# A change to a kernel

A Trainium2 kernel in raw Bass. Each change is traced through the code before it is run; then its result is given, and at the end why.

## The inputs

From the reference program:

~~~python
D_MODEL = 1024
BATCH = 1
SEQ = 256
DEPTH = 1
D_MIX = D_MODEL
D_POOL = D_MIX // 2
D_ATTN = D_MIX - D_POOL
POOL_WINDOWS = (2, 4, 8, 16)
N_POOL_GROUPS = len(POOL_WINDOWS)
POOL_GROUP_DIM = D_POOL // N_POOL_GROUPS
HEAD_DIM = 64
N_HEADS = D_ATTN // HEAD_DIM
DILATION_PAIRS = ((128, 1), (512, 4), (2048, 16))
Q_BLOCK = 128
D_PROJ_IN = D_POOL + 3 * D_ATTN
D_FF = 2816
N_MOD = 9
EPS = 1e-6
DEPTH_2 = 2
N_MIXERS = 2
N_HEADS_2 = D_MODEL // HEAD_DIM
MIX_WIDTH = N_HEADS_2 * HEAD_DIM
N_KV_A = max(1, N_HEADS_2 // 8)
N_KV_B = max(1, N_HEADS_2 // 4)
WINDOW = 128
MOBA_BLOCK = 256
MOBA_TOPK = 3
MOBA_Q_CHUNK = 16
ROPE_THETA = 10000.0
NORM_EPS = 1e-5
NEG = -1e30
N_LAYERS_A = (DEPTH_2 + 1) // 2
N_LAYERS_B = DEPTH_2 // 2
IN_A = 2 * MIX_WIDTH + 2 * N_KV_A * HEAD_DIM
IN_B = 2 * MIX_WIDTH + 2 * N_KV_B * HEAD_DIM
_drawn_inputs = setup_inputs
def setup_inputs(seed=0):
    out = dict(first_inputs(seed))
    for name, value in second_inputs(seed + 1).items():
        if name != "x":
            out[name + "_2"] = value
    return out
def setup_inputs(seed=0):
    import zlib
    import numpy as np
    out = dict(_drawn_inputs(seed))
    spreads = {}
    factors = {'b_ada': 2.69,
     'g_ffn1': 7.367,
     'g_mix': 4.872,
     'pool_scale': 5.284,
     'g_ffn2': 7.279,
     'norm_g_2': 8.0,
     'sinks_a_2': 5.317,
     'final_g_2': 2.943}
    for name, (base, spread) in spreads.items():
        noise = np.random.default_rng([zlib.crc32(name.encode()), seed]).standard_normal(out[name].shape)
        drawn = base * np.exp(spread * noise) if base else spread * noise
        out[name] = jnp.asarray(drawn.astype(out[name].dtype))
    for name, factor in factors.items():
        out[name] = (out[name] * factor).astype(out[name].dtype)
    return out
~~~

## The kernel

This version passes the check below. Parts that the changes do not touch are left out, as marked.

~~~python
from contextlib import ExitStack
import numpy as np
import concourse.bass as bass
from concourse import mybir
F32 = mybir.dt.float32
F32R = mybir.dt.float32r
ALU = mybir.AluOpType
ACT = mybir.ActivationFunctionType
AX_X = mybir.AxisListType.X
P = 128
S = 256
D = 1024
# ... lines 13 to 17 left out
NS = 3
# ... lines 19 to 50 left out
    return out
MIX_NORM = {"pool": 1, "window": 4, "causal": 5}
STAT = {4: 3, 5: 4}
def mixer_plan():
    u, p, r, h, g, y, z = 3 * FB, 0, 0, 0, 0, 0, 0
    mods = MOD_START
    plans = {}
    for name in ("pool", "window", "causal"):
        steps = []
# ... lines 60 to 85 stand in the diff
                    y += 1
                else:
# ... lines 88 to 94 stand in the diff
                h += 4
            elif kind == "MOD":
                st["h"] = h
                mods = 22
            elif kind == "TPV":
# ... lines 100 to 109 stand in the diff
            steps.append(st)
        for st, after in zip(steps, steps[1:]):
            st["next"] = after
        if name == "pool":
            u += 3 * FB
        plans[name] = steps
    assert u == 3 * FB + 12 + 3 * FB + 13 + 14
    return plans, u
PLANS, UNITS = mixer_plan()
BY_ROWS = range(20, 32)
ADA_SLOT = {a: 1 if 9 <= a < 20 else a % 2 for a in range(MOD_START, MOD_UNITS)}
ADA_SLOT.update({a: (0, 2, 1)[(a - 20) % 3] for a in BY_ROWS})
# ... lines 122 to 132 left out
RESIDUAL = {1: 0, 2: 1, 3: 2, 5: 3}
def build(nc, x, c, w_ada, b_ada, g_ffn1, w1_gate, w1_up, w1_down, g_mix, w_in, w_pool, pool_scale, w_out,
          g_ffn2, w2_gate, w2_up, w2_down, g_final, norm_g_2, w_in_a_2, sinks_a_2, w_in_b_2, w_out_2,
          final_g_2, shape_consts, out):
    with ExitStack() as ctx:
        def sb(name, shape, dt=F32):
            return ctx.enter_context(nc.sbuf_tensor(name, shape, dt))
        def sem(name):
            return ctx.enter_context(nc.semaphore(name))
        raw = sb("raw", [P, NS, UNIT])
        whi = sb("whi", [P, NS, UNIT], F32R)
        wlo = sb("wlo", [P, NS, UNIT], F32R)
# ... lines 145 to 158 left out
        kraw = sb("kraw", [P, 2, S])
# ... lines 160 to 184 left out
        rcol = sb("rcol", [P, 2])
# ... lines 186 to 192 left out
        acc = [ctx.enter_context(nc.psum_tensor(f"acc{i}", [P, 512], F32)) for i in range(4)]
# ... lines 194 to 223 left out
        landed = [sem(f"landed{s}") for s in range(NS)]
        hi_done = sem("hi_done")
        lo_done = sem("lo_done")
# ... lines 227 to 258 left out
        plain_mm = sem("plain_mm")
        plain_std = sem("plain_std")
        t_done = sem("t_done")
        nhi_done = sem("nhi_done")
        nlo_done = sem("nlo_done")
        silu_done = sem("silu_done")
        hid_done = sem("hid_done")
        hhi_done = sem("hhi_done")
        hlo_done = sem("hlo_done")
        delta = sem("delta")
        job_done = sem("job_done")
        job_out = sem("job_out")
        z_done = sem("z_done")
        rot_done = sem("rot_done")
        rope_done = sem("rope_done")
        kd_done = sem("kd_done")
        pooled = sem("pooled")
        alibi_done = sem("alibi_done")
        sc_done = sem("sc_done")
        sm_read = sem("sm_read")
        nm_done = sem("nm_done")
        ex_done = sem("ex_done")
        p_done = sem("p_done")
        tp_done = sem("tp_done")
# ... lines 283 to 306 left out
        in_w = {"pool": by_chunk(w_in[0]), "window": by_chunk(w_in_a_2[0]), "causal": by_chunk(w_in_b_2[0])}
        out_w = {"pool": by_chunk(w_out[0]), "window": by_chunk(w_out_2[0]), "causal": by_chunk(w_out_2[1])}
        first_col = {"pool": dict(U=0, Q=512, K=1024, V=1536), "window": dict(Q=0, KV=1024, Z=1280),
                     "causal": dict(Q=0, K=1024, V=1280, Z=1536)}
# ... lines 311 to 317 left out
        def head_place(mixer, local):
            kv = {"pool": local // 2, "window": local // 8, "causal": local // 4}[mixer]
            v = {"pool": local, "window": local // 8, "causal": local // 4}[mixer]
            return local % 2, kv, HD * v
        @block.sync
        def _(sp):
            def load_unit(u, view, add=0, reps=None):
                if u >= NS or reps is not None:
                    sp.wait_ge(lo_done, u - NS + 1 + (3 * reps if reps is not None else 0))
                sp.dma_start(raw[:, u % NS, :].rearrange("p (c n) -> p c n", c=view.shape[1]),
                             view).then_inc(landed[u % NS], 16)
# ... lines 329 to 351 left out
            for f in range(2):
# ... lines 353 to 359 left out
                first = f == 0
                if first:
# ... lines 362 to 368 left out
                for start, end in ((1, 4), (4, FB - 1)) if first else ((0, 4), (4, FB - 1)):
                    with sp.Fori(start, end) as j:
# ... lines 371 to 374 left out
                        if first:
                            load_ada(10, reps=j - 1)
                    if end == 4 and first:
                        sp.dma_start(consts[:, P:C_END], shape_consts[:, P:C_END]).then_inc(tables_in, 16)
                        load_ada(20)
                        load_ada(21)
                    elif end == 4:
                        load_ada(34)
                        load_ada(35)
                load_unit(base + 32, down[:, 2 * (FB - 1):2 * FB, :])
                if first:
                    sp.dma_start(wpool[:, :, :], w_pool[0].rearrange("g c d -> c g d")).then_inc(wpool_in, 16)
                    ada_after = {3 * FB: (19,), 3 * FB + 2: (22,), 3 * FB + 3: (23,), 3 * FB + 4: (24, 25), 3 * FB + 5: (26,),
# ... lines 388 to 394 stand in the diff
                            load_unit(st["u"], out_w[name][:, :, n * UC:(n + 1) * UC])
                        else:
                            at = first_col[name][st["kind"]] + n * UC
                            load_unit(st["u"], in_w[name][:, :, at:at + UC])
                        for a in ada_after.get(st["u"], ()):
                            load_ada(a)
                if first:
                    sp.dma_start(fgain[:, :], final_g_2.rearrange("(a n) -> a n", a=1).to_broadcast([P, D])
                                 ).then_inc(late_in, 16)
# ... lines 404 to 410 left out
        def _(pool):
# ... lines 412 to 420 left out
            def add_squares(k):
                for m in range(1, 4):
# ... lines 423 to 425 left out
                    first = sq[:, 0] if m == 1 else std[:, :]
                    nc.gpsimd.tensor_tensor(std[:, :], first, sq[:, m], ALU.add).then_inc(sqs_done, 1)
# ... lines 428 to 463 left out
            for st in PLANS["pool"]:
                if st["kind"] == "U":
                    pool.wait_ge(job_out, st["p"] + 1)
                    pooling(2 * st["i"])
                    pooling(2 * st["i"] + 1)
                elif st["kind"] == "SC":
# ... lines 470 to 483 left out
        def _(act):
            def high(u, reps=None, by=None):
                if u >= UNITS:
                    return
                n = 16 * (u // NS + 1)
                act.wait_ge(landed[u % NS], n + 16 * reps if reps is not None else n)
                nc.scalar.activation(whi[:, u % NS], raw[:, u % NS], ACT.Copy).then_inc(hi_done, 1)
# ... lines 491 to 507 left out
            def input_high(k, chunks=range(DC)):
                for m in chunks:
                    act.wait_ge(res_done, DC * (3 if k == 4 else 5) + m + 1)
                    nc.scalar.activation(nhi[:, m], hT[:, m], ACT.Copy, scale=input_gain(k, m)).then_inc(nhi_done, 1)
# ... lines 512 to 523 left out
            def job(st):
                kind, i, mixer = st["kind"], st["i"], st["mixer"]
                if kind == "Z":
# ... lines 527 to 529 left out
                bank = acc[st["p"] % 2]
                pair = bank[:, :].rearrange("p (b n) -> p b n", b=2)
                if kind == "U":
                    ins = nc.scalar.activation(tmp[:, 2 * i:2 * i + 2, 8:8 + S], pair, ACT.Copy)
                elif kind == "K":
                    to = kd[:, 2 * i:2 * i + 2] if mixer == "pool" else kraw[:, :, :]
                    ins = nc.scalar.activation(to, pair, ACT.Copy)
                elif kind == "V" and mixer == "pool":
                    ins = nc.scalar.activation(vv[:, :, UC * i:UC * (i + 1)], pair, ACT.Copy)
                elif kind == "V":
                    act.wait_ge(rcol_done, 2)
                    for b in range(2):
                        ins = nc.scalar.activation(vv[:, b, UC * i:UC * (i + 1)], pair[:, b], ACT.Copy,
                                                   scale=rcol[:, b:b + 1])
                elif kind == "KV":
                    nc.scalar.activation(kraw[:, 0], bank[:, 0:S], ACT.Copy)
                    deviation(STAT[4])
                    high(st["u"] + NS)
                    act.wait_ge(rcol_done, 1)
                    for b in range(2):
                        ins = nc.scalar.activation(vv[:, b, 0:P], bank[:, S + b * P:S + (b + 1) * P], ACT.Copy,
                                                   scale=rcol[:, b:b + 1])
                elif kind == "Q":
                    ins = nc.scalar.activation(qT[:, :, :] if mixer == "pool" else qraw[:, :, :], pair, ACT.Copy,
                                               scale=SCALE)
                elif kind == "Z":
                    if i:
                        act.wait_ge(og_done, z_pairs[mixer] + 2 * i)
                    ins = nc.scalar.activation(sz[:, :, :], pair, ACT.Tanh, scale=0.5)
                else:
                    if i:
                        act.wait_ge(ylo_done, st["y"])
                    for n in range(2):
                        ch = 48 + 2 * i + n
                        ins = nc.scalar.activation(kraw[:, n], pair[:, n], ACT.Copy, scale=gainT[:, ch:ch + 1])
                ins.then_inc(job_out, 1)
                if kind == "Z" or (kind == "Q" and st["next"]["kind"] == "TPV") or (kind == "V" and st["next"]["kind"] == "SC"):
                    return
                if kind == "W":
                    act.wait_ge(job_out, st["p"] + 1)
                    nc.scalar.activation(yhi[:, 2 * i:2 * i + 2], kraw[:, :, :], ACT.Copy).then_inc(yhi_done, 1)
                elif kind != "KV":
                    high(st["u"] + NS)
                if kind == "K" and mixer == "causal":
                    deviation(STAT[5])
                    load_exp()
            def duplicate(st):
                act.wait_ge(rope_done, st["r"] + 1)
                for half in range(2):
                    for src in range(2):
                        if st["mixer"] == "window":
                            to, of = kd[64 * half:64 * half + 64, src], kraw[64 * src:64 * src + 64, 0]
                        else:
                            to, of = kd[64 * half:64 * half + 64, src::2], kraw[64 * src:64 * src + 64, :]
                        ins = nc.scalar.activation(to, of, ACT.Copy)
                ins.then_inc(kd_done, 1)
                if st["mixer"] == "window":
                    act.wait_ge(plain_mm, 1)
                    nc.scalar.activation(std[:, :], ss_ps, ACT.Sqrt, bias=tiny[:, 0:1], scale=1.0 / D).then_inc(plain_std, 1)
                    load_exp()
            def softmax(st, heads=range(4)):
                for n in heads:
# ... lines 592 to 594 left out
                    if st["mixer"] == "window":
# ... lines 596 to 601 left out
            def probabilities(st, n):
                h = st["h"] + n
                act.wait_ge(tp_done, h + 1)
                nc.scalar.activation(probT[:, h % 2], tp[h % 2][:, 0:SW], ACT.Copy).then_inc(pt_done, 1)
            def outputs(st, early):
                if not early:
# ... lines 608 to 611 left out
                for n in range(2):
                    g = st["g"] + n
                    act.wait_ge(og_done, g + 1)
                    nc.scalar.activation(yhi[:, y_chunk(st, n)], og[:, g % 2], ACT.Copy).then_inc(yhi_done, 1)
            def mixer(name):
                before = None
                for st in PLANS[name]:
                    if st["kind"] == "Q" and st["next"]["kind"] == "TPV":
                        probabilities(st["next"], 0)
                        probabilities(st["next"], 1)
                        if before["kind"] == "SC" and name != "pool":
                            high(before["after"] + NS)
                    if st["kind"] == "Z" or st["kind"] == "V" and st["next"]["kind"] == "SC":
# ... lines 625 to 632 stand in the diff
                            job(before)
                            softmax(st, (2, 3))
                            st["after"] = before["u"]
                            if before["kind"] == "V" or st["next"]["kind"] != "Q":
                                high(before["u"] + NS)
                        else:
                            softmax(st)
                            high(st["late"] + NS)
                    elif st["kind"] == "TPV":
                        early = before["kind"] == "Q"
                        outputs(st, early)
                        if early and name == "pool":
                            st["next"]["late"] = before["u"]
                        elif early:
                            high(before["u"] + NS)
                    elif st["kind"] in ("OUTB", "OUT"):
                        j = st["i"]
                        if name == "causal":
                            act.wait_ge(fin_mm, j + 1)
                        else:
                            k = MIX_NORM[name] + 1
                            act.wait_ge(delta, DC * RESIDUAL[k] + 2 * j + 2)
# ... lines 655 to 660 left out
                        if j < 3 or name == "causal":
                            high(st["u"] + NS)
                    before = st
            def ffn(f):
# ... lines 665 to 672 left out
                def hidden_high(i, reps=None, buf=0):
                    act.wait_ge(hid_done, n0 + i + 1 + (reps if reps is not None else 0))
                    nc.scalar.activation(hid_hi[buf][:, :, :], hidden, ACT.Copy).then_inc(hhi_done, 1)
# ... lines 676 to 738 left out
            mixer("window")
            high(PLANS["causal"][0]["u"] + 2)
            mixer("causal")
# ... lines 742 to 752 left out
        def _(dve):
# ... lines 754 to 758 left out
            def low(u, reps=None):
                if u >= UNITS:
                    return
                dve.wait_ge(hi_done, u + 1 + (3 * reps if reps is not None else 0))
                nc.vector.tensor_tensor(wlo[:, u % NS], raw[:, u % NS], whi[:, u % NS].bitcast(F32),
                                        ALU.subtract).then_inc(lo_done, 1)
            def residual(k, chunks=range(DC)):
                for m in chunks:
                    dve.wait_ge(delta, DC * RESIDUAL[k] + 2 * (m // 2) + 2)
                    bank = acc[m // 2] if k in (1, 3) else out_acc[RESIDUAL[k]][m // 2]
                    upd = bank[:, (m % 2) * S:(m % 2 + 1) * S]
# ... lines 770 to 804 left out
            def token_column(k):
                dve.wait_ge(rcol_sum, k - 3)
                nc.vector.tensor_copy(rcol[:, :], rcol_ps).then_inc(rcol_done, 1)
            def plain_inverse():
                dve.wait_ge(plain_std, 1)
                link(nc.vector.reciprocal(rstd3, std[:, :]))
            def first_output(chunks):
                for m in chunks:
                    nc.vector.scalar_tensor_tensor(out=hT[:, m], in0=hT[:, m], scalar=gainT[:, gain_col[3] + m:gain_col[3] + m + 1],
                                                   in1=rstd3, op0=ALU.mult, op1=ALU.mult).then_inc(res_done, 1)
# ... lines 815 to 823 left out
            def mod_out(a, count=2, reps=None):
                n = 2 * count
                dve.wait_ge(mod_cols, a + count + (reps if reps is not None else 0))
                late = reps is None and 19 <= a
                ps = (mod3_ps if late and 22 <= a < 30 else mod2_ps if late and a < 32 else mod1_ps)[:, 0:n]
# ... lines 829 to 858 left out
                                                   in1=rstd[:, :], op0=ALU.mult, op1=ALU.mult).then_inc(t_done, 1)
                for m in (2 * i, 2 * i + 1):
                    dve.wait_ge(nhi_done, m + 1)
                    nc.vector.scalar_tensor_tensor(out=nlo[:, m], in0=tn[:, m % 4], scalar=norm_shift(0, m),
                                                   in1=nhi[:, m].bitcast(F32), op0=ALU.add,
                                                   op1=ALU.subtract).then_inc(nlo_done, 1)
            def job(st):
                if st["kind"] == "W":
                    dve.wait_ge(yhi_done, st["y"] + 1)
# ... lines 868 to 874 stand in the diff
            def rope(st):
                one = st["mixer"] == "window" and st["kind"] == "ROTK"
                dve.wait_ge(job_out, st["p"] + 1)
                if st["r"]:
                    dve.wait_ge(rope_done, st["r"])
                if one:
                    src, ps = kraw[:, 0], rot_ps[:, 0:S]
                    a, b, to, co, si = rope_c[:, 0], rope_s[:, 0], kraw[:, 0], cos_r, sin_r
                else:
                    src = kraw[:, :, :] if st["kind"] == "ROTK" else qraw[:, :, :]
                    ps = rot_ps[:, :].rearrange("p (b n) -> p b n", b=2)
                    a, b, co, si = rope_c, rope_s, cos2, sin2
                    to = kraw[:, :, :] if st["kind"] == "ROTK" else qT[:, :, :]
                nc.vector.tensor_tensor(a, src, co, ALU.mult).then_inc(dve_step, 1)
                dve.wait_ge(rot_done, st["r"] + 1)
                steps[0] += 1
                link(nc.vector.tensor_tensor(b, ps, si, ALU.mult))
                nc.vector.tensor_tensor(to, a, b, ALU.add).then_inc(rope_done, 1)
            def masked_max(st, n):
# ... lines 894 to 899 left out
                else:
                    at = C_WIN if st["mixer"] == "window" else C_CAUSAL
# ... lines 902 to 908 left out
                if st["mixer"] == "window":
# ... lines 910 to 914 left out
            def divide(st, n):
# ... lines 916 to 918 left out
                if st["mixer"] == "window":
# ... lines 920 to 935 left out
                                                             op0=ALU.mult, op1=ALU.mult)
                    ins.then_inc(og_done, 1)
                    ch = y_chunk(st, n)
                    dve.wait_ge(yhi_done, st["y"] + n + 1)
                    nc.vector.tensor_tensor(ylo[:, ch], og[:, g % 2], yhi[:, ch].bitcast(F32),
                                            ALU.subtract).then_inc(ylo_done, 1)
            def mixer(name):
                before, query = None, None
                for st in PLANS[name]:
# ... lines 945 to 963 stand in the diff
                                scale_z(before)
                            divide(st, 1)
                            masked_max(st, 2)
                            if before["kind"] == "Z":
                                gate(before)
                        else:
                            divide(st, 0)
                            masked_max(st, 2)
                            divide(st, 1)
# ... lines 973 to 985 stand in the diff
                            residual(MIX_NORM[name] + 1, range(2 * st["i"], 2 * st["i"] + 2))
                        if name == "window":
                            input_low(5, 2 * st["i"])
                            input_low(5, 2 * st["i"] + 1)
                        if st["i"] < 3 or name == "causal":
                            low(st["u"] + NS)
                    elif kind == "ROW":
                        copy_late_row(st["i"])
                    elif kind == "MOD":
                        mod_out(st["i"])
                    before = st
# ... lines 997 to 1000 left out
            def gate(st):
                dve.wait_ge(job_out, st["p"] + 1)
                pair = acc[st["p"] % 2][:, :].rearrange("p (b n) -> p b n", b=2)
                nc.vector.scalar_tensor_tensor(out=sz[:, :, :], in0=sz[:, :, :], scalar=1.0, in1=pair, op0=ALU.add,
                                               op1=ALU.mult).then_inc(z_done, 1)
            def ffn(f):
# ... lines 1007 to 1019 left out
                low(base + 3)
                dve.wait_ge(ffn_used, done + 2)
                hidden_product(0)
                low(base + 4)
# ... lines 1024 to 1028 left out
                for start, end in ((0, FB - 2),) if f == 0 else ((0, 2), (2, 6), (6, FB - 2)):
                    with dve.Fori(start, end) as j:
                        u = base + 2
                        low(u + 3, reps=j)
                        dve.wait_ge(ffn_used, 3 * j + (done + 4))
                        hidden_product(1, reps=j)
                        low(u + 4, reps=j)
                        hidden_low(1, reps=j)
                        low(u + 5, reps=j)
# ... lines 1038 to 1049 left out
                low(u + 3)
# ... lines 1051 to 1053 left out
                low(u + 4)
                if f == 0:
                    low(u + 5)
# ... lines 1057 to 1067 left out
                else:
# ... lines 1069 to 1073 left out
                    low(u + 5)
# ... lines 1075 to 1097 left out
            for i in range(4):
                if i:
                    copy_row(2 * i)
                if i == 3:
                    low(0)
# ... lines 1103 to 1105 left out
            low(1)
            low(2)
# ... lines 1108 to 1110 left out
            low(FFN_UNIT[0] + 3 * FB + 2)
# ... lines 1112 to 1116 left out
            low(FFN_UNIT[1] + 2)
            ffn(1)
            low(FFN_UNIT[1] + 3 * FB + 2)
            dve.wait_ge(late_in, 32)
            dve.wait_ge(cols_done, 1)
            mixer("window")
            low(PLANS["causal"][0]["u"] + 2)
            mixer("causal")
# ... lines 1125 to 1135 left out
        def _(pe):
            mm = nc.tensor.matmul
            def split_product(to, stat_hi, stat_lo, mov_hi, mov_lo, first, last):
                mm(to, stat_hi, mov_hi, start=first, stop=False, skip_group_check=True)
                mm(to, stat_hi, mov_lo, start=False, stop=False, skip_group_check=True)
                return mm(to, stat_lo, mov_hi, start=False, stop=last, skip_group_check=True)
            def sum_squares(k, m, first, last=False):
# ... lines 1143 to 1147 left out
                mm(ss_ps, ones[:, :], src, start=first, stop=last).then_inc(ss_done, 1)
# ... lines 1149 to 1188 left out
            def project(bank, slot, k=None, chunks=(0, 1), over=range(DC)):
                hi, lo = rows8(whi, slot), rows8(wlo, slot)
                order = [(m, ch) for m in chunks for ch in range(DC)]
                if k is not None:
                    order = [(m, ch) for ch in over for m in chunks]
                for m, ch in order:
# ... lines 1195 to 1197 left out
                    ins = split_product(bank[:, m * S:(m + 1) * S], hi[:, ch, at], lo[:, ch, at],
                                        nhi[:, ch], nlo[:, ch], ch == 0 and (k is None or m == 0), ch == DC - 1)
                return ins
            def project_rows(bank, slot, col, width, at0):
                hi, lo = rows8(whi, slot), rows8(wlo, slot)
                for b in range(2):
                    for ch in range(DC):
                        tok = slice(b * P, (b + 1) * P)
                        to = bank[:, at0 + b * width:at0 + (b + 1) * width]
                        w = slice(col, col + width)
                        mm(to, nhi[:, ch, tok], hi[:, ch, w], start=(ch == 0), stop=False, skip_group_check=True)
                        mm(to, nhi[:, ch, tok], lo[:, ch, w], start=False, stop=False, skip_group_check=True)
                        ins = mm(to, nlo[:, ch, tok], hi[:, ch, w], start=False, stop=(ch == DC - 1),
                                 skip_group_check=True)
                return ins
            def job(st):
                kind, p = st["kind"], st["p"]
                if p >= 2:
                    pe.wait_ge(job_out, p - 1)
# ... lines 1217 to 1227 stand in the diff
                    pe.wait_ge(wpool_in, 16)
                    for n in range(2):
                        g = 2 * st["i"] + n
                        ins = mm(bank[:, n * S:(n + 1) * S], wpool[:, g], tmp[:, g, 8:8 + S], start=True, stop=True)
                    ins.then_inc(job_done, 1)
                    return
                u = st["u"]
                pe.wait_ge(lo_done, u + 1)
                k = MIX_NORM[st["mixer"]] if st["first"] else None
# ... lines 1237 to 1247 stand in the diff
                elif kind == "Q" and st["next"]["kind"] == "TPV":
                    project(bank, u % NS, chunks=(0,))
                    if st["mixer"] == "pool":
                        pe.wait_ge(macc_done, 29)
                        pe.wait_ge(mod_done, 28)
                    transposes(st["next"], 0)
                    transposes(st["next"], 1)
                    ins = project(bank, u % NS, chunks=(1,))
                elif kind == "Z":
                    if st["mixer"] == "window" and st["i"] == 0:
# ... lines 1258 to 1260 left out
                    project(bank, u % NS, chunks=(0,))
                    scores(st["next"], (0, 1))
                    ins = project(bank, u % NS, chunks=(1,))
                else:
                    ins = project(bank, u % NS, k)
                ins.then_inc(job_done, 1)
                if st["first"] and st["mixer"] != "pool":
                    for n, m in enumerate((None, 4, 5, 6, 7)):
                        sum_squares(STAT[k], m, n == 0, n == 4)
            def token_columns(k):
                pe.wait_ge(rstd_done, k - 3)
                for b in range(2):
                    ins = mm(rcol_ps[:, b:b + 1], rstd[:, b * P:(b + 1) * P], ident[:, 0:1], start=True, stop=True)
                ins.then_inc(rcol_sum, 1)
            def rotate(st):
                pe.wait_ge(job_out, st["p"] + 1)
                if st["r"]:
                    pe.wait_ge(rope_done, st["r"])
                if st["h_before"]:
                    pe.wait_ge(sm_read, st["h_before"])
                if st["kind"] == "ROTK" and st["mixer"] == "window":
                    mm(rot_ps[:, 0:S], rotation, kraw[:, 0], start=True, stop=True).then_inc(rot_done, 1)
                else:
                    src = kraw if st["kind"] == "ROTK" else qraw
                    mm(rot_ps[:, :], rotation, src[:, :, :].rearrange("p b n -> p (b n)"), start=True,
                       stop=True).then_inc(rot_done, 1)
            def scores(st, heads):
                if st["mixer"] == "pool":
                    pe.wait_ge(job_out, st["q"] + 1)
                    pe.wait_ge(mod_done, st["mods"])
                else:
                    pe.wait_ge(rope_done, st["rots"])
                    pe.wait_ge(kd_done, 1 if st["mixer"] == "window" else 2)
# ... lines 1294 to 1310 left out
            def values(st, pair):
# ... lines 1312 to 1315 left out
                if st["mixer"] == "window" and st["local"] == 0:
# ... lines 1317 to 1326 left out
            def attend(st, early):
                if not early:
# ... lines 1329 to 1333 left out
                if st["next"]["kind"] == "ROTQ":
                    rotate(st["next"])
# ... lines 1336 to 1339 left out
            def out_product(st, j, m, chunks, first, last):
                hi, lo = rows8(whi, st["u"] % NS), rows8(wlo, st["u"] % NS)
                at = slice(m * P, (m + 1) * P)
                for ch in chunks:
                    if j == 0 and m == 0:
                        y_ready(st, ch)
                    to = out_acc[RESIDUAL[MIX_NORM[st["mixer"]] + 1]][j]
                    ins = split_product(to[:, m * S:(m + 1) * S], hi[:, ch, at], lo[:, ch, at], yhi[:, ch],
                                        ylo[:, ch], first and ch == chunks[0], last and ch == chunks[-1])
                return ins
            def out_rows(st, j, b, chunks, last):
                hi, lo = rows8(whi, st["u"] % NS), rows8(wlo, st["u"] % NS)
                tok = slice(b * P, (b + 1) * P)
                to = out_acc["last"][j][:, b * S:(b + 1) * S]
                for ch in chunks:
                    if j == 0 and b == 0:
                        y_ready(st, ch)
                    mm(to, yhi[:, ch, tok], hi[:, ch], start=False, stop=False, skip_group_check=True)
                    mm(to, yhi[:, ch, tok], lo[:, ch], start=False, stop=False, skip_group_check=True)
                    ins = mm(to, ylo[:, ch, tok], hi[:, ch], start=False, stop=last and ch == chunks[-1],
                             skip_group_check=True)
                return ins
            def residual_rows(j):
                for b in range(2):
                    for n in range(2):
                        at = b * S + n * P
                        mm(out_acc["last"][j][:, at:at + P], hT[:, 2 * j + n, b * P:(b + 1) * P], ident,
                           start=(b == 0 and n == 0), stop=False, skip_group_check=True)
            def out_step(st, before):
                kind, last_layer = st["kind"], st["mixer"] == "causal"
                j = st["i"]
                k = MIX_NORM[st["mixer"]] + 1
                early, late = range(0, 6), range(6, 8)
# ... lines 1373 to 1395 stand in the diff
                    return
                if kind == "OUTA":
                    out_product(st, 0, 0, early, True, False)
                    if st["mixer"] == "pool":
# ... lines 1400 to 1408 stand in the diff
                    for m in range(2):
                        out_product(st, j, m, range(DC), True, True).then_inc(delta, 1)
                        if k == 2:
                            sums_within(k, 2 * j + m)
            def mixer(name):
                before = None
                for st in PLANS[name]:
                    kind = st["kind"]
                    if st.get("job"):
                        job(st)
                    elif kind in ("ROTK", "ROTQ"):
                        if before["kind"] != "TPV":
                            rotate(st)
                    elif kind == "SC":
                        if st["next"]["kind"] == "OUTA" and name == "pool":
                            scores(st, (0, 1))
                        else:
# ... lines 1426 to 1432 stand in the diff
                    elif kind == "MOD":
                        ps = mod3_ps
                        if st["i"] == 30:
                            pe.wait_ge(sm_read, st["h"])
                            ps = mod2_ps
                        pe.wait_ge(mod_done, st["i"])
                        mod_sum(st["i"], ps[:, 0:2])
                        mod_sum(st["i"] + 1, ps[:, 2:4])
                    before = st
            def ffn(f):
                base, n0, k = FFN_UNIT[f], FB * f, FFN_NORM[f]
                def gate(u, i, reps=None, norm=None):
                    add = reps if reps is not None else 0
                    pe.wait_ge(lo_done, u + 1 + 3 * add)
                    if n0 + i > 0:
                        pe.wait_ge(silu_done, n0 + i + add)
                    if norm == 0:
                        project(sc[0], u % NS, norm, over=range(0, 2))
                        pair_sums(3)
                    project(sc[0], u % NS, norm, over=range(2 if norm == 0 else 0, DC)).then_inc(ffn_used, 1)
                def up(u, i, reps=None):
                    add = reps if reps is not None else 0
                    pe.wait_ge(lo_done, u + 1 + 3 * add)
                    if n0 + i > 0:
                        pe.wait_ge(hid_done, n0 + i + add)
                    project(sc[1], u % NS).then_inc(ffn_used, 1)
                def down(u, i, reps=None, buf=0):
                    add = reps if reps is not None else 0
                    hi, lo = rows2(whi, u % NS), rows2(wlo, u % NS)
                    first = reps is None and i == 0
                    pe.wait_ge(lo_done, u + 1 + 3 * add)
                    pe.wait_ge(hlo_done, n0 + i + 1 + add)
                    for m in range(DC):
                        for n in range(2):
                            at = slice(m * P, (m + 1) * P)
                            ins = split_product(acc[m // 2][:, (m % 2) * S:(m % 2 + 1) * S], hi[:, n, at], lo[:, n, at],
                                                hid_hi[buf][:, n], hid_lo[buf][:, n],
                                                first and m % 2 == 0 and n == 0, False)
# ... lines 1471 to 1500 left out
                for m, ins in down(base + 32, FB - 1, buf=1):
                    ins.then_inc(delta, 1)
# ... lines 1503 to 1542 left out
            mixer("window")
            mixer("causal")
tnum = {0: 0, 1: 1, 2: 2, 4: 3, 5: 4}
z_pairs = {"window": 4, "causal": 12}
def y_chunk(st, n):
    return st["local"] // 2 + n + (4 if st["mixer"] == "pool" else 0)
def heads_before_rotations():
    done = 0
    for name in ("pool", "window", "causal"):
        for st in PLANS[name]:
            if st["kind"] == "TPV":
                done = st["h"] + 4
            elif st["kind"] in ("ROTK", "ROTQ"):
# ... lines 1556 to 1575 left out
~~~

## The check

Each version is built for the chip and then run in the instruction-level simulator with its race detector on. The run must end, and the outputs must be finite and agree with the reference within bounds. A version can fail by a data race, a semaphore race, a deadlock, NaN or inf, wrong values, a read of memory that it has not written, or a refusal by the build. The simulator fills memory that was never written with NaN and refuses most reads of bytes that still belong to an earlier tile. The race detector takes semaphore waits and drains, with what follows from them, as order. Queue order serves between TensorE's matmuls and transposes, except in the row-tile case below; on another engine it does not order a compute instruction's write after an earlier compute instruction's read, whatever the distance. It also counts as data races, when nothing orders them, two engines on one PSUM bank and 32-partition quadrant, reads included; two matmuls from different row tiles of one tiling mode into one bank and quadrant; and two Pool instructions in which different Q7 cores both read or both write the same 16 partitions, the cores being counted from each operand's start partition. A wait on an engine's compute instruction covers its earlier compute instructions. Most reads of SBUF or PSUM bytes last written under another tensor's name are refused, padding included.

## Change 1, to the kernel above

~~~diff
--- before.py
+++ after.py
@@ -60,26 +60,27 @@
         first_job, first_head, first_pair, first_y, first_rot = p, h, g, y, r
         if name == "pool":
             order = ["U0", "ROW23", "U1", "MOD22", "ROW24", "K0", "ROW25", "K1", "MOD24", "ROW26", "V0", "ROW27", "Q0",
-                     "MOD26", "ROW28", "W0", "W1", "V1", "SC0", "Q1", "TPV0", "SC1", "OUTA", "TPV1", "OUTB", "ROW29",
+                     "MOD26", "ROW28", "W0", "W1", "V1", "SC0", "Q1", "TPV0", "SC1", "OUTA", "OUTC",
+                     "TPV1", "OUTB", "ROW29",
                      "OUT1", "MOD28", "ROW30", "OUT2", "ROW31", "OUT3", "MOD30"]
         else:
-            order = ["KV0", "Q0"] if name == "window" else ["K0", "V0", "Q0"]
-            order += ["ROTK", "ROTQ", "Z0", "SC0"]
+            order = ["KV0", "ROTK", "Q0"] if name == "window" else ["K0", "Q0", "ROTK", "V0"]
+            order += ["ROTQ", "Z0", "SC0"]
             for i in range(1, 4):
                 order += [f"Q{i}", f"TPV{i - 1}", "ROTQ", f"Z{i}", f"SC{i}"]
-            order += ["OUTA", "TPV3", "OUTB", "OUT1", "OUT2", "OUT3"]
+            order += ["OUTA", "OUTC", "TPV3", "OUTB", "OUT1", "OUT2", "OUT3"]
         for what in order:
             kind, i = what.rstrip("0123456789"), what.lstrip("ABCDEFGHIJKLMNOPQRSTUVWXYZ")
             i = int(i) if i else 0
             st = dict(kind=kind, i=i, mixer=name)
             if kind in ("U", "K", "V", "KV", "Q", "Z", "W"):
-                st.update(job=True, p=p, first=p == first_job)
+                st.update(job=True, p=p, first=p == first_job, second=p == first_job + 1)
                 if kind == "Q":
                     q = p
                 p += 1
                 st["zs"] = z if kind == "Z" and i else 0
                 st["z"] = z
-                st["rcol"] = name != "pool" and kind == "Q" and i == 0
+                st["rcol"] = kind == {"pool": "", "window": "Q", "causal": "V"}[name] and i == 0
                 z += kind == "Z"
                 if kind == "W":
                     st["y"] = y
@@ -88,7 +89,7 @@
                     st["u"] = u
                     u += 1
             elif kind in ("ROTK", "ROTQ"):
-                st.update(r=r, p=p - 1 if kind == "ROTQ" else first_job)
+                st.update(r=r, p=q if kind == "ROTQ" else first_job)
                 r += 1
             elif kind == "SC":
                 st.update(h=h, local=h - first_head, rots=r, mods=mods, q=q)
@@ -100,10 +101,10 @@
                 st.update(h=first_head + 4 * i, g=g, y=y, local=4 * i)
                 g += 2
                 y += 2
-            elif kind in ("OUTA", "OUTB", "OUT"):
-                st["u"] = u
+            elif kind in ("OUTA", "OUTB", "OUTC", "OUT"):
+                st["u"] = u + (kind == "OUTC")
                 st["first_y"] = first_y
-                if kind != "OUTA":
+                if kind in ("OUTB", "OUT"):
                     u += 1
             st["jobs"] = p
             st["zs_all"] = z
@@ -388,7 +389,7 @@
                                  3 * FB + 6: (27,), 3 * FB + 7: (28,), 3 * FB + 10: (29,), 3 * FB + 11: (30, 31)}
                 for name in ("pool",) if first else ("window", "causal"):
                     for st in PLANS[name]:
-                        if "u" not in st or st["kind"] == "OUTA":
+                        if "u" not in st or st["kind"] in ("OUTA", "OUTC"):
                             continue
                         n = st["i"] if st["kind"] != "OUTB" else 0
                         if st["kind"] in ("OUTB", "OUT"):
@@ -625,8 +626,10 @@
                         pass
                     elif st.get("job"):
                         job(st)
-                    elif st["kind"] == "ROTK":
+                    elif st["kind"] == "ROTK" and name == "causal":
                         duplicate(st)
+                    elif st["kind"] == "ROTQ" and name == "window" and before["i"] == 0:
+                        duplicate(PLANS[name][1])
                     elif st["kind"] == "SC":
                         if before["kind"] in ("Z", "V"):
                             softmax(st, (0, 1))
@@ -868,7 +871,7 @@
                     i = st["i"]
                     nc.vector.tensor_tensor(ylo[:, 2 * i:2 * i + 2], kraw[:, :, :], yhi[:, 2 * i:2 * i + 2].bitcast(F32),
                                             ALU.subtract).then_inc(ylo_done, 1)
-                elif st["kind"] == "Q" and st["next"]["kind"] in ("TPV", "ROTK") or st["next"]["kind"] == "SC":
+                elif st["kind"] == "Q" and st["next"]["kind"] in ("TPV", "ROTK", "ROTQ") or st["next"]["kind"] == "SC":
                     pass
                 else:
                     low(st["u"] + NS)
@@ -945,19 +948,28 @@
                     kind = st["kind"]
                     if kind == "Q":
                         query = st
-                    if kind == "V" and name == "causal" or kind == "Q" and name == "window" and st["rcol"]:
+                    if st.get("rcol"):
                         token_column(MIX_NORM[name])
+                        if name == "window":
+                            low(st["u"] - 1 + NS)
                     if st.get("first") and name != "pool":
                         token_scales(MIX_NORM[name])
-                    if st.get("job"):
+                    if kind == "KV" or kind == "V" and name == "causal":
+                        pass
+                    elif st.get("job"):
                         job(st)
-                    elif kind in ("ROTK", "ROTQ"):
+                    elif kind == "ROTK":
                         rope(st)
-                        if kind == "ROTQ":
-                            low(query["u"] + NS)
+                    elif kind == "ROTQ" and query["i"] == 0:
+                        rope(st)
+                        low(query["u"] + NS)
+                        if name == "causal":
+                            low(query["u"] + 1 + NS)
                     elif kind == "SC":
                         masked_max(st, 0)
                         masked_max(st, 1)
+                        if before["kind"] == "Z" and before["i"]:
+                            low(query["u"] + NS)
                         if before["kind"] in ("Z", "V"):
                             divide(st, 0)
                             if before["kind"] == "Z":
@@ -973,13 +985,14 @@
                         masked_max(st, 3)
                         divide(st, 2)
                         divide(st, 3)
+                        if name == "window" and before["i"] == 0:
+                            plain_inverse()
+                        elif name == "window" and before["i"] < 3:
+                            first_output(range(4 * before["i"] - 4, 4 * before["i"]))
                         low((before if before["kind"] in ("Z", "V") else query)["u"] + NS)
-                        if name == "window":
-                            if before["i"] == 0:
-                                plain_inverse()
-                            elif before["i"] < 3:
-                                first_output(range(4 * before["i"] - 4, 4 * before["i"]))
                     elif kind == "TPV":
+                        if st["next"]["kind"] == "ROTQ":
+                            rope(st["next"])
                         outputs(st)
                     elif kind in ("OUTB", "OUT"):
                         if name != "causal":
@@ -1217,11 +1230,11 @@
                 if st["zs"]:
                     pe.wait_ge(z_done, st["zs"])
                 bank = acc[p % 2]
-                if st["mixer"] == "window" and (st["first"] or st["rcol"]):
+                if st["mixer"] == "window" and (st["first"] or st["second"]):
                     pe.wait_ge(res_done, DC * 3 + 2 * (p % 2) + 2)
                 elif st["mixer"] == "causal" and st["first"]:
                     pe.wait_ge(res_done, DC * 5 + 6)
-                elif st["mixer"] == "causal" and kind == "V":
+                elif st["mixer"] == "causal" and st["second"]:
                     pe.wait_ge(res_done, DC * 5 + 8)
                 if kind == "W":
                     pe.wait_ge(pooled, 2 * st["i"] + 2)
@@ -1237,11 +1250,13 @@
                 if kind == "V" and st["next"]["kind"] == "SC":
                     scores(st["next"], (0, 1))
                 if kind == "V":
+                    if st["rcol"]:
+                        token_columns(MIX_NORM[st["mixer"]])
                     ins = project_rows(bank, u % NS, 0, UC, 0)
                 elif kind == "KV":
                     project(bank, u % NS, k, chunks=(0,))
                     ins = project_rows(bank, u % NS, P, P, S)
-                elif st.get("rcol"):
+                elif st["rcol"]:
                     project(bank, u % NS, chunks=(0,))
                     token_columns(MIX_NORM[st["mixer"]])
                     ins = project(bank, u % NS, chunks=(1,))
@@ -1373,23 +1388,27 @@
                 if kind in ("OUTA", "OUT"):
                     pe.wait_ge(lo_done, st["u"] + 1)
                     pe.wait_ge(job_out, st["jobs"] - (kind == "OUTA"))
-                    if kind == "OUT" and st["zs_all"]:
+                elif kind == "OUTC":
+                    pe.wait_ge(lo_done, st["u"] + 1)
+                    pe.wait_ge(job_out, st["jobs"])
+                    if st["zs_all"]:
                         pe.wait_ge(z_done, st["zs_all"])
                 if last_layer:
                     if kind == "OUTA":
                         residual_rows(0)
                         out_rows(st, 0, 0, early, False)
                         out_rows(st, 0, 1, early, False)
-                        pe.wait_ge(job_out, st["jobs"])
-                        pe.wait_ge(z_done, st["zs_all"])
+                        return
+                    if kind == "OUTC":
                         residual_rows(1)
+                        out_rows(st, 1, 0, early, False)
+                        out_rows(st, 1, 1, early, False)
                         return
-                    if kind == "OUTB":
-                        out_rows(st, 0, 0, late, True)
-                        ins = out_rows(st, 0, 1, late, True)
+                    if kind == "OUTB" or j == 1:
+                        out_rows(st, j, 0, late, True)
+                        ins = out_rows(st, j, 1, late, True)
                     else:
-                        if j >= 2:
-                            residual_rows(j)
+                        residual_rows(j)
                         out_rows(st, j, 0, range(DC), True)
                         ins = out_rows(st, j, 1, range(DC), True)
                     ins.then_inc(fin_mm, 1)
@@ -1400,9 +1419,13 @@
                         scores(before, (2, 3))
                     out_product(st, 0, 1, early, False, False)
                     return
-                if kind == "OUTB":
-                    out_product(st, 0, 0, late, False, True).then_inc(delta, 1)
-                    out_product(st, 0, 1, late, False, True).then_inc(delta, 1)
+                if kind == "OUTC":
+                    out_product(st, 1, 0, early, True, False)
+                    out_product(st, 1, 1, early, False, False)
+                    return
+                if kind == "OUTB" or j == 1:
+                    out_product(st, j, 0, late, False, True).then_inc(delta, 1)
+                    out_product(st, j, 1, late, False, True).then_inc(delta, 1)
                 else:
                     if j >= 2:
                         pe.wait_ge(res_done, DC * k + 2 * (j - 1))
@@ -1426,7 +1449,7 @@
                             scores(st, (2, 3) if before["kind"] in ("Z", "V") else range(4))
                     elif kind == "TPV":
                         attend(st, before["kind"] == "Q")
-                    elif kind in ("OUTA", "OUTB", "OUT"):
+                    elif kind in ("OUTA", "OUTB", "OUTC", "OUT"):
                         out_step(st, before)
                     elif kind == "ROW":
                         late_rows(st["i"])
~~~

### Trace

1. The hunks in order.
- Plan lists: OUTC joins all three mixers. Window becomes `["KV0", "ROTK", "Q0"]`, causal `["K0", "Q0", "ROTK", "V0"]`. `second` is added, and `rcol` now marks window Q0 and causal V0.
- Rotation: ROTQ takes `p=q`; ROTK keeps `first_job`.
- OUT units: OUTC uses `u + 1` and does not advance `u`.
- SP: OUTC is skipped for loads.
- ACT mixer: `duplicate` for window moves to the first ROTQ.
- DVE job: a Q followed by ROTQ no longer does `low`.
- DVE mixer: `token_column` is called on `rcol`, KV/V skip `job`, and rope and `low` are rearranged. The second DVE mixer hunk moves `plain_inverse`/`first_output` before `low` and puts `rope` inside TPV.
- PE job waits: `res_done` waits are keyed by `second`.
- PE job body: `token_columns` moves into V for causal.
- PE out_step: OUTC does early products into out_acc[..][1], for rows (causal) and columns (pool, window).
- PE mixer: OUTC is dispatched to `out_step`.

2. Unit counts. Pool has U2, K2, V2, Q2 and four OUT units, 12 in all. Window has KV, 4 Q, 4 Z and 4 OUT, 13. Causal has 14. OUTC adds none, because `if kind in ("OUTB", "OUT"): u += 1`. The assertion `u == 3 * FB + 12 + 3 * FB + 13 + 14` still holds.

3. Does OUTC in pool wait on a weight that cannot arrive? Relative units are V1=6, Q1=7, OUTB=8, OUT1=9, so OUTC has unit 9 and waits `lo_done` for it. Unit 9 is made by `low(V1.u + NS)` at the end of SC0 on DVE, through `low((before if before["kind"] in ("Z", "V") else query)["u"] + NS)`. ACT makes its high part in SC0 with `if before["kind"] == "V" or ...: high(before["u"] + NS)`. Both precede SC1, and neither needs OUTC. The wait is satisfiable.

4. Does an OUTC entry disturb `before`? On ACT, TPV1 reads `before["kind"] == "Q"`. That was false after OUTA and is false after OUTC; PE's `attend(st, before["kind"] == "Q")` is the same. OUTA still has SC1 as `before` for `scores(before, (2, 3))`. The bank map `out_acc` is left out. The OUTC wait `job_out >= st["jobs"]` covers the last projection evacuated from acc.

5. Now the window start. Pool has ten jobs: U0, U1, K0, K1, V0, Q0, W0, W1, V1, Q1, so KV0 has p=10 and Q0 has p=11. ROTK has `p = first_job = 10`. `job_out` gets one increment per job from `ins.then_inc(job_out, 1)`, and stands at 10 before KV0 is evacuated.

6. ACT at KV0. It writes `kraw[:, 0]`, runs `deviation(STAT[4])` and `high(st["u"] + NS)`, then executes `act.wait_ge(rcol_done, 1)`. Only after that do the two scaled copies into `vv` issue, and the second of them carries `job_out` from 10 to 11. So `job_out >= 11` requires `rcol_done >= 1`.

7. Who increments `rcol_done`? `token_column(k)`: `dve.wait_ge(rcol_sum, k - 3)` followed by `tensor_copy(rcol...)​.then_inc(rcol_done, 1)`. One call per non-pool mixer agrees with the waits of 1 for window and 2 for causal V. Its input `rcol_sum` comes from PE `token_columns(4)`.

8. DVE in the new order. At KV0, `st.get("rcol")` is false, since window's `rcol` is `kind == "Q"`. `token_scales(4)` runs because KV0 is first, and then `if kind == "KV" ...: pass`. Next comes ROTK: `rope(st)` begins with `dve.wait_ge(job_out, st["p"] + 1)`, which is 11. `token_column` belongs to Q0, the following entry. DVE therefore waits for `job_out` 11 before reaching the only increment that ACT needs to produce it.

9. Could something release it another way? In the previous order KV0, Q0, ROTK, the Q0 entry ran `token_column` before `rope`. The new diff has no call at KV0 or ROTK. The wait in `rope` precedes its first arithmetic, and an engine's program does not pass its own wait. `job_out` cannot reach 11 through Q0 either, because ACT is still inside KV0.

10. PE in the new order. After KV0 and its `sum_squares`, ROTK is met with `before` = KV0, so `if before["kind"] != "TPV": rotate(st)` runs. `rotate` opens with `pe.wait_ge(job_out, st["p"] + 1)`, again 11. `token_columns(4)` lies inside Q0's job: `elif st["rcol"]: project(...chunks=(0,)); token_columns(...)`. Hence `rcol_sum` also stays 0. This is a second cycle: PE waits on ACT, ACT on DVE's `rcol_done`, and that on PE's `rcol_sum`.

11. Causal, briefly. The order is K0, Q0, ROTK, V0. K0 evacuates with a plain Copy into `kraw` and increments `job_out` without `rcol_done`, so ROTK's wait for K0 can be met. At V0, PE runs `token_columns` before `project_rows`, DVE runs `token_column`, and ACT then waits `rcol_done` 2. That order has no such cycle. The window start is the faulty one, since KV0 holds both the key and the scaled value under one `job_out` increment.

12. Weighing. The cycle in steps 6 to 10 depends on no timing: ACT stands at `rcol_done >= 1`, DVE and PE at `job_out >= 11`. The pool mixer runs before it; its OUTC waits are satisfiable, and what can be seen of its bank use is guarded. The unseen `out_acc` map leaves only a small chance of an earlier race. The forecast is a hang at the beginning of the window mixer.

Verdict before the run: it deadlocks (chance of passing: 2 in 100).

### Result

The version deadlocked.

~~~text
DeadlockException: Deadlock detected!
simulate(): machine quiescent with 24 timeline(s) still parked — deadlock:
  core 0 I-1980: parked on SemWait { wait: SyncWait { sync_type: semaphore, id: 153, ant_name: Some("job_out"), wait_mode: sem_ge_imm, wait_value: Some(11), wait_reg: None }, receive_overhead_ns: 7 }
  core 0 I-316: parked on SemWait { wait: SyncWait { sync_type: semaphore, id: 104, ant_name: Some("lo_done"), wait_mode: sem_ge_imm, wait_value: Some(82), wait_reg: None }, receive_overhead_ns: 0 }
  core 0 I-4915: parked on SemWait { wait: SyncWait { sync_type: semaphore, id: 153, ant_name: Some("job_out"), wait_mode: sem_ge_imm, wait_value: Some(11), wait_reg: None }, receive_overhead_ns: 12 }
  core 0 I-516: parked on SemWait { wait: SyncWait { sync_type: semaphore, id: 130, ant_name: Some("sq_done"), wait_mode: sem_ge_imm, wait_value: Some(34), wait_reg: None }, receive_overhead_ns: 35 }
  core 0 I-934: parked on SemWait { wait: SyncWait { sync_type: semaphore, id: 138, ant_name: Some("rcol_done"), wait_mode: sem_ge_imm, wait_value: Some(1), wait_reg: None }, receive_overhead_ns: 8 }
[cut]
~~~

## Trying a fix

Steps 6 to 10 found it: I-1980 and I-4915 park on `job_out` 11, another line on `rcol_done` 1. ROTK needs only `kraw`, which the earlier `high` signal covers. Also, TPV0 has `i` 0, so `duplicate` would run twice; testing for Q confines it.

~~~diff
--- before.py
+++ after.py
@@ -629,5 +629,5 @@
                     elif st["kind"] == "ROTK" and name == "causal":
                         duplicate(st)
-                    elif st["kind"] == "ROTQ" and name == "window" and before["i"] == 0:
+                    elif st["kind"] == "ROTQ" and name == "window" and before["kind"] == "Q":
                         duplicate(PLANS[name][1])
                     elif st["kind"] == "SC":
@@ -878,5 +878,8 @@
             def rope(st):
                 one = st["mixer"] == "window" and st["kind"] == "ROTK"
-                dve.wait_ge(job_out, st["p"] + 1)
+                if one:
+                    dve.wait_ge(hi_done, PLANS["window"][0]["u"] + NS + 1)
+                else:
+                    dve.wait_ge(job_out, st["p"] + 1)
                 if st["r"]:
                     dve.wait_ge(rope_done, st["r"])
@@ -1289,5 +1292,8 @@
                 ins.then_inc(rcol_sum, 1)
             def rotate(st):
-                pe.wait_ge(job_out, st["p"] + 1)
+                if st["kind"] == "ROTK" and st["mixer"] == "window":
+                    pe.wait_ge(hi_done, PLANS["window"][0]["u"] + NS + 1)
+                else:
+                    pe.wait_ge(job_out, st["p"] + 1)
                 if st["r"]:
                     pe.wait_ge(rope_done, st["r"])
~~~

`high` for KV0's unit plus `NS` follows the `kraw` copy and `deviation` on ACT and needs no `rcol_done`, so ROTK can finish and PE can reach `token_columns`. The guard on `duplicate` keeps `kd_done` at 1 through window. The remaining risk lies in left-out lines: `rcol_ps` may share a bank with `rot_ps`, `attend` may not suit the earlier `rope`, and `out_acc` may hide a collision. A pass is somewhat more likely than not. Chance of passing: 66 in 100.

The patched version passed the check.

The pass confirms that the printed order now runs to its end; the patched version was not run on a chip. The patch cures the cycle and keeps KV0, ROTK, Q0, but waits for more than `kraw` needs: `hi_done` at KV0's unit plus `NS` also follows `deviation` and `high`. For `kraw` alone, a signal on its copy would suffice; whether `rot_ps` shares a bank with what `deviation` reads stands in left-out lines. The `duplicate` hunk was not tested alone, so the run does not show that it was needed. The doubts about `rcol_ps`, `attend` and `out_acc` were guesses at left-out lines.

## Why change 1 failed

A wait may stand ahead of other code on its engine only if the count it asks for can be reached without that code, whatever chain of engines lies between. Before the change, Q0 preceded ROTK, so `token_columns` and `token_column` ran first on PE and DVE. A chip would hang too, since the Trainium skill's page "Debugging Trainium Hangs" lists unsatisfiable semaphore waits as a cause; it was not run there.

The trace in hindsight. Steps 6 to 10 decided it, and they hold.

Step 1 is false where it says "`duplicate` for window moves to the first ROTQ". The test `before["i"] == 0` holds for Q0 and again for TPV0, so two ROTQ entries match. The second call would rewrite `kd` and take `kd_done` to 2 within window, the value that causal `scores` waits for. The failing run stopped before this; the patched version tests `before["kind"] == "Q"`, which in window only the first ROTQ meets. Step 1 is also too broad in "KV/V skip `job`": on DVE this holds for KV and for causal V, while the V entries of pool still reach `job`.

Step 4 left `out_acc` open, as its map is left out. The pass of the patched version found no fault there under the check.

To carry over. When a schedule entry moves ahead of another, compare each engine's waits in the moved entry with the increments that now stand behind them, especially where one increment marks several results. When a condition identifies an entry by its index, list every predecessor carrying that index.
